# A change to a kernel

A Trainium2 kernel in raw Bass. Each change is traced through the code before it is run; then its result is given, and at the end why.

## The inputs

From the reference program:

~~~python
D_MODEL = 1024
BATCH = 1
SEQ = 512
DEPTH = 2
BRANCH_W = D_MODEL // 2
N_BRANCHES = 3
POOL_WINDOWS = (2, 4, 8, 16)
POOL_GROUPS = 4
POOL_GROUP_W = BRANCH_W // POOL_GROUPS
RET_HEADS = 4
RET_HEAD_DIM = BRANCH_W // RET_HEADS
RET_CHUNK = 128
ROPE_BASE = 10000.0
RWKV_HEAD_DIM = 64
RWKV_HEADS = BRANCH_W // RWKV_HEAD_DIM
RWKV_W_LORA = 64
RWKV_A_LORA = 64
RWKV_SHIFT_W = 3 * BRANCH_W + RWKV_W_LORA + RWKV_A_LORA
IN_SPLIT_SIZES = (BRANCH_W, BRANCH_W, BRANCH_W, BRANCH_W, BRANCH_W, BRANCH_W,
                  RWKV_SHIFT_W, BRANCH_W, N_BRANCHES * D_MODEL)
D_IN = sum(IN_SPLIT_SIZES)
NORM_EPS = 1e-6
RET_NORM_EPS = 1e-5
RWKV_NORM_EPS = 64e-5
D_MIX = D_MODEL
HEAD_DIM = 64
D_SC = D_MIX // 4
D_ATT = D_MIX // 2
D_CC = D_MIX // 4
N_Q_HEADS = D_ATT // HEAD_DIM
N_KV_HEADS = 2
GQA_GROUP = N_Q_HEADS // N_KV_HEADS
SC_WIDTH = 3
CC_WIDTH = 31
WINDOW = 128
BLOCK = 128
ROPE_THETA = 10000.0
D_FF = 2816
LN_EPS = 1e-5
ALPHA = (2.0 * DEPTH) ** 0.25
def setup_inputs(seed=0):
    out = dict(first_inputs(seed))
    for name, value in second_inputs(seed + 1).items():
        if name != "x":
            out[name + "_2"] = value
    return out
def setup_inputs(seed=0):
    import zlib
    import numpy as np
    out = dict(_drawn_inputs(seed))
    spreads = {}
    factors = {'b_ada': 4.332,
     'pool_scale': 3.501,
     'ret_norm_g': 6.714,
     'rwkv_w2': 7.247,
     'rwkv_a0': 7.234,
     'rwkv_k_k': 4.161,
     'rwkv_k_a': 4.036,
     'rwkv_ln_w': 6.194,
     'rwkv_ln_b': 40.415,
     'attn_sink_2': 8.0,
     'cc_conv_b_2': 8.0,
     'cc_ln_g_2': 8.0,
     'cc_ln_b_2': 8.0}
    for name, (base, spread) in spreads.items():
        noise = np.random.default_rng([zlib.crc32(name.encode()), seed]).standard_normal(out[name].shape)
        drawn = base * np.exp(spread * noise) if base else spread * noise
        out[name] = __import__('jax').numpy.asarray(drawn.astype(out[name].dtype))
    for name, factor in factors.items():
        out[name] = (out[name] * factor).astype(out[name].dtype)
    return out
~~~

## The kernel

This version passes the check below. Parts that the changes do not touch are left out, as marked.

~~~python
from contextlib import ExitStack
import itertools
import numpy as np
import concourse.bass as bass
from concourse import mybir
F32 = mybir.dt.float32
FR = mybir.dt.float32r
I32 = mybir.dt.int32
U32 = mybir.dt.uint32
ALU = mybir.AluOpType
ACT = mybir.ActivationFunctionType
AX = mybir.AxisListType
# ... lines 13 to 65 left out
def constants():
# ... lines 67 to 75 left out
    out["misc"] = np.stack([fr[p % 64], sign], 1).astype(np.float32)
# ... lines 77 to 94 left out
    out["reset"] = np.broadcast_to((i % 128 != 0).astype(np.float32), (128, 512)).copy()
    cnt = np.stack([1.0 / np.minimum(i[:16] + 1, w) for w in POOLW]).reshape(-1)
    out["invcnt"] = np.broadcast_to(cnt.astype(np.float32), (128, 64)).copy()
# ... lines 98 to 100 left out
    both = np.stack([np.cos(ang[:64]), np.sin(ang[:64]) * sg[:64]])
# ... lines 102 to 132 left out
        assert key not in self.new, key
# ... lines 134 to 175 left out
class Kernel:
# ... lines 177 to 194 left out
    def col(self, key, j=0):
        c = self.colspec.at[key] + j
        return self.cols[:, c:c + 1]
    def bank(self, key):
        return self.banks[self.bank_of[key]]
# ... lines 200 to 207 left out
    def memory(self):
# ... lines 209 to 220 left out
        self.misc = a("misc", 2)
# ... lines 222 to 232 left out
        self.tmp = [a(f"tmp{i}", 512) for i in range(2)]
# ... lines 234 to 260 left out
        self.qr, self.kr, self.sw = b("qr", 512, c=cw), b("kr", 512, c=cw), b("sw", 512, c=cw)
        self.onat, self.sgr = self.sw, b("sgr", 512, c=cw)
        self.cosr, self.sinr = b("cosr", 512, c=cw), b("sinr", 512, c=cw)
# ... lines 264 to 315 left out
class Lane:
# ... lines 317 to 324 left out
    def up(self, *keys):
        self.n += 1
        for key in keys:
            self.k.marks.put(key, self.name, self.n)
        return self.k.sem(self.name), 1
# ... lines 330 to 335 left out
    def wait_ge(self, *keys):
        if self.serial:
            self.reach(self.name, self.n)
        for key in keys:
            self.reach(*self.k.marks.of(key))
# ... lines 341 to 344 left out
    def load(self, dst, src, key):
        sem = self.k.sem("ld_" + "_".join(map(str, key)))
        self.k.marks.put(key, "ld_" + "_".join(map(str, key)), 16)
        return self.e.dma_start(dst, src).then_inc(sem, 16)
# ... lines 349 to 379 left out
    def steps(self, n=8, mid=None):
        i = self.take()
        for s in range(n):
            if self.paced and s in self.at_steps and self.room():
                self.one()
            if s == n - 1:
                self.spend(i)
            yield
            if mid and s == n // 2 - 1:
                mid()
    def along(self, *ops):
        ops = itertools.chain(*ops)
        for _ in self.steps():
            next(ops, None)
            yield
        drain(ops)
    def now(self, n=8):
        drain(self.steps(n))
# ... lines 398 to 424 left out
ENGINES = ("pe", "dve", "act", "pool")
ALL = lambda name: tuple((name, e) for e in ENGINES)
class TensorE(Lane):
# ... lines 428 to 437 left out
    def bank(self, rota, key):
        slot = rota.take()
        if slot in self.k.slots:
            self.wait_ge(("free", self.k.slots[slot]))
        self.k.slots[slot] = key
        self.k.bank_of[key] = slot
        return self.k.banks[slot]
# ... lines 445 to 483 left out
        for key, p in zip(keys, pieces):
# ... lines 485 to 549 left out
        bank = self.bank(self.ps, ("xT", d))
# ... lines 551 to 586 left out
    def rows(self, l):
        k = self.k
        for i in range(4):
            bank = self.bank(self.ps, ("row", l, i))
            self.wait_ge(("dg", l, i), ("ones",))
            self.e.matmul(bank[:, :], k.ones[:, :], k.tmp[i % 2][:, :], start=True, stop=True).then_inc(*self.up(("row", l, i)))
# ... lines 593 to 595 left out
    def layer_a(self, l, nxt):
# ... lines 597 to 608 left out
        self.at(("ch", l))
# ... lines 610 to 619 left out
    def gate_unit(self, l, n, m):
        yield from self.proj(l, ("bg", l, n, m), 5248 + n * 1024 + m * 128, self.side3 if n else self.pool3)
    def pool(self, l):
        k = self.k
        for g in range(5):
            if 0 < g < 4:
                yield from self.proj(l, ("pu", l, g), g * 128, self.pool3)
            elif g:
                yield from self.gate_unit(l, 0, 0)
# ... lines 629 to 636 left out
    def branch(self, l, n, gates):
# ... lines 638 to 642 left out
        for m2 in range(4):
            for m in (2 * m2, 2 * m2 + 1):
                if m >= gates:
                    yield from self.gate_unit(l, n, m)
            yield from self.gemm([("by", l, n, 2 * m2 + i) for i in range(2)], "w_branch", (l, n), 256 * m2, oh, ol,
                                 lambda d: (("oh", l, n, d), ("ol", l, n, d)), rota, nk=4, by_k=n == 2 and m2 == 0)
    def last_gates(self, l):
        for m in range(8):
            yield from self.gate_unit(l, 2, m)
# ... lines 652 to 670 left out
    def retention(self, l):
        k = self.k
        for h in range(5):
            if h < 4:
                yield from self.proj(l, ("rqk", l, h, 0), 1024 + h * 128, self.side3)
            else:
                yield from self.gate_unit(l, 1, 0)
            if h:
                self.retain(l, h - 1)
            if h < 4:
                yield from self.proj(l, ("rqk", l, h, 1), 1536 + h * 128, self.side3)
            else:
                yield from self.gate_unit(l, 1, 1)
# ... lines 684 to 691 left out
            if h < 4:
                for j in range(4):
                    bank = self.bank(self.side3, ("rs", l, h, j))
                    self.wait_ge(("rot", l, h, 0), ("rot", l, h, 1))
# ... lines 696 to 702 left out
        bank = self.bank(self.side3, ("ro", l, h))
# ... lines 704 to 746 left out
        bank = self.bank(self.small3, key)
# ... lines 748 to 764 left out
        both = lambda p, q: k.AR[q:q + 64, p * 1024:(p + 1) * 1024].rearrange("p (two n) -> p two n", two=2)[:, :, cs]
# ... lines 766 to 773 left out
        bank = self.bank(self.ps, ("ct", at))
# ... lines 775 to 822 left out
        bank = self.bank(self.ps, ("cy", at, 5))
# ... lines 824 to 829 left out
        bank = self.bank(self.ps, ("cW", at))
# ... lines 831 to 838 left out
        bank = self.bank(self.ps, ("cw", at, 5))
# ... lines 840 to 846 left out
        bank = self.bank(self.ps, ("cS", at))
# ... lines 848 to 865 left out
        bank = self.bank(self.ps, ("cY", at))
# ... lines 867 to 886 left out
        bank = self.bank(self.ps, ("cT", (l, c, g)))
# ... lines 888 to 994 left out
        bank = self.bank(self.ps, ("qt", l, t))
# ... lines 996 to 999 left out
        bank = self.bank(self.ps, ("kt", l, a))
# ... lines 1001 to 1014 left out
        bank = self.bank(self.norm1, ("cm", l))
# ... lines 1016 to 1020 left out
        bank = self.bank(self.norm1, ("cv", l))
# ... lines 1022 to 1041 left out
        bank = self.bank(self.rows_rota, ("aot", l, nb))
# ... lines 1043 to 1082 left out
class VectorE(Lane):
    at_steps = (2, 6)
    norm_steps = (54, 60, 63, 64, 66, 71)
    def tt(self, o, a, b, op):
        return self.e.tensor_tensor(o, a, b, op)
    def ts(self, o, a, s1, s2, op0, op1=None):
        return self.e.tensor_scalar(o, a, s1, s2, op0) if op1 is None else self.e.tensor_scalar(o, a, s1, s2, op0, op1)
# ... lines 1090 to 1099 left out
    def program(self):
# ... lines 1101 to 1112 left out
        for t in range(4):
            self.wait_ge(("xr", ("A", 0), t))
            self.ts(k.xs[:, t * 1024:(t + 1) * 1024], k.x_tile(t), k.stat[:, 4 + t:5 + t], None, ALU.mult).then_inc(
# ... lines 1116 to 1122 left out
    def complements(self):
        k = self.k
        for l in range(DEPTH):
            for to, name, n in ((0, "mu_r", 13), (13, "k_a", 4)):
                c = k.colspec.at[(name, l)]
                self.ts(k.less[l][:, to:to + n], k.cols[:, c:c + n], -1.0, 1.0, ALU.mult, ALU.add).then_inc(*self.up(("less", l, to)))
    def angles(self):
# ... lines 1130 to 1134 left out
        self.wait_ge(("misc",))
        self.ts(pos, pos, k.misc[:, 0:1], None, ALU.mult).then_inc(*self.up())
# ... lines 1137 to 1142 left out
        for i, off in enumerate((0.25, 0.0)):
            ang = (k.cosr, k.sinr)[i][:, :]
            self.wait_ge()
            self.ts(turns, pos, float(1 / (2 * np.pi)), off, ALU.mult, ALU.add).then_inc(*self.up())
            yield
            self.wait_ge()
            self.ts(turns, turns, big, None, ALU.add).then_inc(*self.up())
            self.wait_ge()
            self.ts(turns, turns, big, None, ALU.subtract).then_inc(*self.up())
# ... lines 1152 to 1162 left out
            self.ts(ang, ang, float(off * 2 * np.pi), pi, ALU.add, ALU.min).then_inc(*self.up())
            self.wait_ge()
            self.ts(ang, ang, -pi, None, ALU.max).then_inc(*self.up(("ang", i)))
# ... lines 1166 to 1211 left out
    def rows(self, l):
        k = self.k
        for i in range(4):
            c = 16 + 4 * i if i < 2 else 4 * i - 8
            self.wait_ge(("ident",), *([("row", l, i - 2)] if i > 1 else []))
            self.tt(V4(k.tmp[i % 2]), k.ident[:, :].unsqueeze(1).broadcast_to([128, 4, 128]),
# ... lines 1218 to 1226 left out
    def layer_a(self, l, nxt):
# ... lines 1228 to 1238 left out
        self.at(("ch", l))
# ... lines 1240 to 1262 left out
    def gate_unit(self, l, n, m):
        yield from self.steps()
    def pool(self, l):
# ... lines 1266 to 1268 left out
        for g in range(5):
            if g:
                yield from self.steps()
            if g:
                self.wait_ge(("pd", l, g - 1))
                self.stt(sg, k.bank(("pd", l, g - 1))[:, :], k.col(("pool_scale", l), g - 1), sg, ALU.mult, ALU.mult).then_inc(
                    *self.up(("pm", l, g - 1), ("free", ("pd", l, g - 1))))
                self.lower(HALF(k.ol, g - 1), sg, HALF(k.oh, g - 1), [("oh", l, 0, g - 1)], [("ol", l, 0, g - 1)])
            if g == 4:
                break
            src, n, i, w = u, 1, 0, POOLW[g]
            while n < w:
                dst = s[i]
                self.wait_ge(("puc", l, g))
                self.tt(dst[:, n:512], src[:, n:512], src[:, 0:512 - n], ALU.add).then_inc(*self.up())
                self.wait_ge()
                self.e.tensor_copy(dst[:, 0:n], src[:, 0:n]).then_inc(*self.up())
                src, n, i = dst, 2 * n, 1 - i
            dd = s[i]
            self.wait_ge(("wcnt",), *([("pd", l, g - 1)] if g else []))
            self.stt(dd, src, 1.0 / w, u, ALU.mult, ALU.subtract).then_inc(*self.up())
            self.wait_ge()
            self.tt(dd[:, 0:16], src[:, 0:16], k.wcnt[:, g * 16:(g + 1) * 16], ALU.mult).then_inc(*self.up())
            self.wait_ge()
            self.tt(dd[:, 0:16], dd[:, 0:16], u[:, 0:16], ALU.subtract).then_inc(*self.up(("pdd", l, g)))
            if g:
                yield from self.steps()
            self.wait_ge(("pzs", l, g))
            self.tt(sg, k.bank(("pz", l, g))[:, :], sg, ALU.mult).then_inc(*self.up(("free", ("pz", l, g))))
    def branch(self, l, n, gates):
        left = ()
        for m2 in range(4):
            for m in (2 * m2, 2 * m2 + 1):
                if m >= gates:
                    yield from self.along(left)
                    left = ()
            pair = self.out_pair(l, 3) if n == 2 and m2 == 0 else iter(())
            next(pair, None)
            yield from self.along(pair)
            left = self.gated(l, n, m2)
            if n != 1:
                drain(left)
        self.left = left
        if n == 2:
            k = self.k
            self.lower(HALF(k.ml, 7), HALF(k.mrg, 7), HALF(k.mh, 7), [("mh", l, 7)], [("ml", l, 7)])
    def gated(self, l, n, m2):
        k = self.k
        for m in (2 * m2, 2 * m2 + 1):
            s = HALF(k.sg2, m) if n == 2 else k.tmp[m % 2][:, :]
            acc = HALF(k.mrg, m)
            y = ("by", l, n, m)
            self.wait_ge(y, ("bs", l, n, m))
            self.tt(acc if n == 0 else s, s, k.bank(y)[:, :], ALU.mult).then_inc(
                *self.up(("free", y), *([("bt", l, n, m)] if n == 0 else [])))
            yield
            if n:
                self.wait_ge()
                self.tt(acc, acc, s, ALU.add).then_inc(*self.up(("bt", l, n, m)))
                yield
            if n == 2 and m:
                self.lower(HALF(k.ml, m - 1), HALF(k.mrg, m - 1), HALF(k.mh, m - 1), [("mh", l, m - 1)], [("ml", l, m - 1)])
    def last_gates(self, l):
        for m in range(8):
            yield from self.steps()
    def out_part(self, l):
        for p in range(4):
            yield from self.along(self.out_pair(l, p - 1) if p else self.left)
    def out_pair(self, l, p):
        k = self.k
        y, z, key = HALF(k.KH, p), HALF(k.ogs, p), ("og", l, p)
        self.wait_ge(("ogs", l, p))
        self.tt(z, z, k.bank(key)[:, :], ALU.mult).then_inc(*self.up(("free", key)))
        yield
        self.wait_ge(("cyo", (l, 3, p // 2)))
        self.tt(y, y, z, ALU.mult).then_inc(*self.up(("oy", l, p)))
        for _ in range(4):
            yield
        self.lower(HALF(k.ol, p), y, HALF(k.oh, p), [("oh", l, 2, p)], [("ol", l, 2, p)])
    def rope(self, l, h, j):
        k = self.k
        dst = (k.qr, k.kr)[j][:, :]
# ... lines 1351 to 1363 stand in the diff
        yield
    def retained(self, l):
        k = self.k
        for _ in range(4):
            yield from self.steps()
        self.vs = self.decayed(l)
        next(self.vs)
    def decayed(self, l):
        k = self.k
        for t in range(4):
            key = ("rv", l, t)
            self.wait_ge(key, ("gam",), *ALL(("ch", l)))
            self.tt(V4(HALF(k.vret, t)), V4(k.bank(key)), k.gam[:, 4 * t:4 * t + 4].unsqueeze(2).broadcast_to([128, 4, 128]),
                    ALU.mult).then_inc(*self.up(("rvv", l, t), ("free", key)))
            yield
    def retention(self, l):
        k = self.k
# ... lines 1381 to 1387 stand in the diff
            if h:
                yield from self.along(self.spread(l, h - 1), itertools.islice(q, 1), self.level(l, h - 1), q)
            else:
                yield from self.along(q)
            if h == 4:
                drain(self.finish(l, 3))
            if h < 4:
                yield from self.along(self.finish_and_rope(l, h))
                self.wait_ge(("rgs", l, h))
                self.tt(k.sgr[:, :], k.bank(("rg", l, h))[:, :], k.sgr[:, :], ALU.mult).then_inc(
                    *self.up(("rgz", l, h), ("free", ("rg", l, h))))
                for j in range(4):
                    self.wait_ge(("rs", l, h, j), ("gmask",), *([("ro", l, h - 1)] if h else []))
                    self.tt(k.pt[:, TRI[j]:TRI[j] + 128], k.bank(("rs", l, h, j))[:, 0:128], k.gmask[:, 128:256],
                            ALU.mult).then_inc(*self.up(("rp", l, h, j), *([("free", ("rs", l, h, 3))] if j == 3 else [])))
                    yield
            yield
        self.at(("rd", l))
    def finish(self, l, h):
        k = self.k
        self.wait_ge(("rt", l, h))
        self.stt(k.sgr[:, :], k.bank(("rt", l, h))[:, :], k.col(("ret_g", l), h), k.sgr[:, :], ALU.mult,
                 ALU.mult).then_inc(*self.up(("ry", l, h), ("free", ("rt", l, h))))
        yield
        self.lower(HALF(k.ol, h), k.sgr[:, :], HALF(k.oh, h), [("oh", l, 1, h)], [("ol", l, 1, h)])
        yield
    def finish_and_rope(self, l, h):
        turn = self.rope(l, h, 1)
# ... lines 1416 to 1422 stand in the diff
        yield from turn
    def spread(self, l, h):
        st, ob = self.k.stat, self.k.bank(("ro", l, h))
        for i in range(4):
            self.wait_ge(("ro", l, h))
            self.e.bn_stats(st[:, 16 + 6 * i:22 + 6 * i], ob[:, i * 128:(i + 1) * 128]).then_inc(*self.up())
        yield
        for i in range(4):
            self.wait_ge()
            self.e.bn_aggr(st[:, 2 * i:2 * i + 2], st[:, 16 + 6 * i:22 + 6 * i]).then_inc(
                *self.up(*([("rst", l, h)] if i == 3 else [])))
        yield
    def level(self, l, h):
        k = self.k
        st, ob = k.stat, k.bank(("ro", l, h))
        for i in range(4):
            self.wait_ge(("rr", l, h), *([("rt", l, h - 1)] if h else []))
            self.ts(k.onat[:, i * 128:(i + 1) * 128], ob[:, i * 128:(i + 1) * 128], st[:, 2 * i:2 * i + 1],
                    st[:, 8 + i:9 + i], ALU.subtract, ALU.mult).then_inc(
                *self.up(*([("rn", l, h), ("free", ("ro", l, h))] if i == 3 else [])))
            if i % 2:
                yield
    def shifted(self, key, mu, out, done):
        k = self.k
        self.wait_ge(("ppc", key))
        self.stt(out, k.bank(key)[:, :], mu, k.PP[:, 0:512], ALU.mult, ALU.add).then_inc(*self.up(("pp", key), ("free", key), *done))
    def rwkv(self, l):
        k = self.k
        RT = [x[:, :] for x in k.RT]
        self.shifted(("wa", l), k.less[l][:, 12:13], k.wa[:, :], [("wam", l)])
        yield
        for p in range(4):
            mu = lambda n: k.col((n, l), p)
            sg, cum = RT[0], RT[1]
            self.wait_ge(("wsg", l, p), ("reset", l))
            self.e.tensor_tensor_scan(cum, k.reset[:, :], sg, 0.0, ALU.mult, ALU.add).then_inc(*self.up())
            c4 = cum.rearrange("p (c n) -> p c n", c=4)
            e4 = k.em[:, 16 * p:16 * p + 16]
            self.wait_ge()
            self.e.tensor_copy(e4[:, 12:16], c4[:, :, 63]).then_inc(*self.up())
            self.wait_ge()
            self.tt(e4[:, 8:12], c4[:, :, 127], e4[:, 12:16], ALU.subtract).then_inc(*self.up())
            self.wait_ge()
            self.e.tensor_copy(e4[:, 4:8], c4[:, :, 127]).then_inc(*self.up())
            self.wait_ge()
            self.tt(c4, c4, e4[:, 12:16].unsqueeze(2).broadcast_to([128, 4, 128]), ALU.subtract).then_inc(*self.up())
            self.wait_ge()
            self.tt(sg, cum, sg, ALU.subtract).then_inc(*self.up(("wcum", l, p)))
            E1, E2, E3 = RT[2], RT[1], RT[0]
            r = RT[3]
            self.shifted(("wr", l, p), k.less[l][:, p:p + 1], r, [])
            AR = k.AR[:, p * 1024:(p + 1) * 1024]
            self.wait_ge(("wE", l, p))
            self.tt(AR[:, 512:1024], r, E1, ALU.mult).then_inc(*self.up())
            if p:
                self.now()
            if p and not l:
                next(self.spare, None)
            yield
            self.now()
            if p and not l:
                next(self.spare, None)
            if p:
                yield
            kt = RT[4]
            self.shifted(("wk", l, p), k.less[l][:, 4 + p:5 + p], kt, [])
            a = RT[5]
            kk, q, am = RT[7], RT[6], RT[2]
            self.wait_ge()
            self.ts(kk, kt, mu("k_k"), None, ALU.mult).then_inc(*self.up(("wkk", l, p)))
            if not p:
                yield
            self.now()
            self.wait_ge(("wq", l, p))
            self.ts(k.nq[:, :], k.bank(("wq", l, p))[:, 0:8], 1e-24, None, ALU.max).then_inc(
                *self.up(("wqm", l, p), ("free", ("wq", l, p))))
            self.wait_ge(("wk_a", l, p))
            self.tt(kt, am, kt, ALU.mult).then_inc(*self.up())
            self.wait_ge()
            self.stt(r, r, mu("r_k"), kt, ALU.mult, ALU.mult).then_inc(*self.up(("wrk", l, p)))
# ... lines 1503 to 1534 left out
    def chunk(self, l, c, g):
# ... lines 1536 to 1542 left out
        self.wait_ge(("gmask",), ("m1",), *([] if c or g else ALL(("ch", l))))
# ... lines 1544 to 1612 left out
    def moments(self, l, c, g):
# ... lines 1614 to 1621 left out
        self.ts(hs[:, 0:4], hs[:, 0:4], 1.0 / 64, None, ALU.mult).then_inc(*self.up())
# ... lines 1623 to 1639 left out
        key = ("cT", (l, c, g))
# ... lines 1641 to 1672 left out
    def add(self, l, half, t):
        k = self.k
        tm, key = k.tmp[t % 2][:, :], ("wo", l, half, t)
# ... lines 1676 to 1704 left out
    def ffn(self, l, name, ln, nxt, eps):
# ... lines 1706 to 1709 left out
        for m in range(NFF):
# ... lines 1711 to 1715 left out
            tm = k.tmp[m % 2][:, :]
# ... lines 1717 to 1767 left out
    def mixer(self, l):
# ... lines 1769 to 1771 left out
        self.wait_ge(*ALL(st))
# ... lines 1773 to 1807 left out
    def rope_q(self, l, t):
        k = self.k
        heads = lambda y: y[:, :].rearrange("p (a h n) -> p a h n", a=1, h=8)
        tab = lambda j: k.rtab[:, 128 * t + 64 * j:128 * t + 64 * j + 64].rearrange("p (a h n) -> p a h n", a=1, h=1).broadcast_to(
# ... lines 1812 to 1814 left out
        self.turned_by(o, heads(k.qs), x, tab(0), tab(1))
        self.tt(o, o, heads(k.qs), ALU.add).then_inc(*self.up(("qn", l, t), ("free", ("q", l, t))))
    def rope_k(self, l, a):
        k = self.k
        heads = lambda y: y.rearrange("p (t h n) -> p t h n", t=2, h=2)
        tab = lambda j: k.rtab[:, 256 * a:256 * a + 256].rearrange("p (t c h n) -> p t c h n", t=2, c=2, h=1)[:, :, j, :, :].broadcast_to(
# ... lines 1821 to 1824 left out
        self.turned_by(o, tm, x, tab(0), tab(1))
        self.tt(o, o, tm, ALU.add).then_inc(*self.up(("kn", l, a)))
    def conv_pair(self, l, j):
        k = self.k
        cp = k.ccp[:, :].rearrange("p (j n) -> p j n", j=2)
        yield from self.steps()
        yield from self.steps()
# ... lines 1832 to 1834 left out
    def out_half(self, l):
        for n, _ in enumerate(self.steps(), 1):
# ... lines 1837 to 1839 left out
        yield from self.steps()
# ... lines 1841 to 1843 left out
    def short_conv(self, l):
# ... lines 1845 to 1847 left out
        for j in range(2):
            for n, _ in enumerate(self.steps(), 1):
# ... lines 1850 to 1852 left out
            yield from self.steps()
# ... lines 1854 to 1856 left out
            for n, _ in enumerate(self.steps(), 1):
                self.wait_ge()
                if n == 1:
                    self.ts(z[1], sp[:, j, 0:512], k.col(("sc", l, 0), j), None, ALU.mult).then_inc(*self.up())
# ... lines 1861 to 1868 left out
    def wide_conv(self, l):
        k = self.k
        cp = k.ccp[:, :].rearrange("p (j n) -> p j n", j=2)
        for j in range(2):
            ac = HALF(k.acc, j)
            self.wait_ge()
            self.ts(ac, cp[:, j, 0:512], k.col(("cc", l, 0), j), k.col(("cc_b", l), j), ALU.mult, ALU.add).then_inc(*self.up())
# ... lines 1876 to 1887 left out
        self.ts(z[:, 0:512], k.bank(("cv", l))[:, :], 1e-5, None, ALU.add).then_inc(*self.up(("cve", l), ("free", ("cv", l))))
# ... lines 1889 to 1916 left out
        key = ("aot", l, nb)
        self.lower(v8(k.xl8), k.bank(key)[:, :].rearrange("p (j n) -> p j n", j=4), v8(k.xh8), [("xah", l, nb)],
                   [("free", key)] + ([("xl", l, j) for j in range(2, 6)] if nb == 3 else []))
    def scores(self, l, nb, half, k0, nk):
# ... lines 1921 to 1935 left out
        self.ts(s[:, 4:8], s[:, 0:4], -1.0, None, ALU.mult).then_inc(*self.up())
# ... lines 1937 to 1956 left out
class ScalarE(Lane):
# ... lines 1958 to 1961 left out
    def halve(self, i, n):
        self.wait_raw(n)
        self.wait_ge(*([("used", i - RING)] if i >= RING else []))
        self.e.copy(self.k.halves(i)[0], self.k.raw_unit(n)).then_inc(*self.up(("hi", i)))
    def program(self):
# ... lines 1967 to 1971 left out
        self.e.copy(k.c2[:, :].rearrange("p (d two) -> p d two", two=2)[:, :, 0], k.cact[:, 0:8]).then_inc(*self.up(("c2h",)))
# ... lines 1973 to 2001 left out
    def ada(self, l, blocks):
        k = self.k
        for q in blocks:
# ... lines 2005 to 2009 left out
            self.e.copy(k.gate[0:2, 512:1024], k.bank(key)[0:2, :]).then_inc(*self.up(("adr", l, q), ("free", key)))
# ... lines 2011 to 2013 left out
            self.e.copy(HALF(k.gate, q - 4), k.bank(key)[:, :]).then_inc(*self.up(("gate", l, q - 4), ("free", key)))
            yield
    def rows(self, l):
        k = self.k
        for i in range(4):
            key = ("row", l, i)
            self.wait_ge(key, *([("ol", l - 1, 2, 3)] if l else []))
            self.e.copy(HALF(k.KH, i), k.bank(key)[:, :]).then_inc(*self.up(("rowc", l, i), ("free", key)))
            yield
    def layer_a(self, l, nxt):
# ... lines 2024 to 2027 left out
        for i in used[1:]:
            self.spend(i)
        self.wait_ge(("x", st, 3), *([("xd", t) for t in range(4)] if l else []))
        side = itertools.chain(self.pool(l), self.branch(l, 0, 1))
        mix(self.rwkv(l), whole(side), 37, 18)
        drain(side)
        self.at(("ch", l))
        side = itertools.chain(self.retained(l), weave(itertools.chain(
            self.retention(l), self.last_gates(l), self.branch(l, 1, 2)), self.adas_of(l), 8))
        self.paced = True
        mix(self.chunks(l), side, 132, SIDE[l])
        drain(side)
        self.at(("out", l))
        drain(self.out_part(l))
        self.paced = False
        drain(weave(self.branch(l, 2, 8), self.rows(l + 1) if l + 1 < DEPTH else iter(()), 8))
        self.at(("wo", l))
        self.w_out(l, nxt)
    def gate_unit(self, l, n, m):
        k = self.k
        yield from self.steps()
        key = ("bg", l, n, m)
        if n == 2:
            self.wait_ge(key, *ALL(("rd", l)))
            o = HALF(k.sg2, m)
        else:
            self.wait_ge(key, *([("bt", l, n, m - 2)] if m > 1 else [("bt", l, 0, m + 6)] if n else [("xo", l - 1, 1, 3)] if l else []))
            o = k.tmp[m % 2][:, :]
        self.act(o, k.bank(key)[:, :], ACT.Sigmoid).then_inc(*self.up(("bs", l, n, m), ("free", key)))
    def pool(self, l):
        k = self.k
        u, sg = k.pt1[:, 1024:1536], k.pt1[:, 1536:2048]
        for g in range(5):
            if 0 < g < 4:
                yield from self.steps()
            elif g:
                yield from self.gate_unit(l, 0, 0)
            if g:
                self.wait_ge(("pm", l, g - 1), ("hT", ("A", l), 3, 1) if l else ("xT", 7))
                self.e.copy(HALF(k.oh, g - 1), sg).then_inc(*self.up(("oh", l, 0, g - 1)))
            if g == 4:
                break
            self.wait_ge(("pu", l, g), *([("pdd", l, g - 1)] if g else []))
            self.e.copy(u, k.bank(("pu", l, g))[:, :]).then_inc(*self.up(("puc", l, g), ("free", ("pu", l, g))))
            if g:
                yield from self.steps()
            self.wait_ge(("pz", l, g), *([("ol", l, 0, g - 1)] if g else []))
            self.act(sg, k.bank(("pz", l, g))[:, :], ACT.Sigmoid).then_inc(*self.up(("pzs", l, g)))
    def branch(self, l, n, gates):
        k = self.k
        for m2 in range(4):
            for m in (2 * m2, 2 * m2 + 1):
                if m >= gates:
                    yield from self.gate_unit(l, n, m)
            yield from self.along(self.out_pair(l, 3) if n == 2 and m2 == 0 else ())
            if n == 2:
                for m in (2 * m2, 2 * m2 + 1):
                    self.wait_ge(("bt", l, 2, m), ("cY", (l, 3, 1)))
                    self.e.copy(HALF(k.mh, m), HALF(k.mrg, m)).then_inc(*self.up(("mh", l, m)))
    def last_gates(self, l):
        for m in range(8):
            yield from self.gate_unit(l, 2, m)
    def out_part(self, l):
        k = self.k
        for p in range(4):
            yield from self.along(self.out_pair(l, p - 1) if p else ())
            key = ("og", l, p)
            self.wait_ge(key, *ALL(("rd", l)))
            self.act(HALF(k.ogs, p), k.bank(key)[:, :], ACT.Sigmoid).then_inc(*self.up(("ogs", l, p)))
    def out_pair(self, l, p):
        for _ in range(3):
            yield
        self.wait_ge(("oy", l, p), ("by", l, 1, 7))
        self.e.copy(HALF(self.k.oh, p), HALF(self.k.KH, p)).then_inc(*self.up(("oh", l, 2, p)))
    def retained(self, l):
        if l == 0:
            self.sines(l)
        for _ in range(4):
            yield from self.steps()
    def retention(self, l):
# ... lines 2108 to 2116 stand in the diff
                for j in range(4):
                    if j < 3:
                        key = ("rs", l, h, j)
                        n = 512 - 128 * j
                        self.wait_ge(key, ("rp", l, h, j))
                        self.e.copy(k.pt[:, TRI[j] + 128:TRI[j] + n], k.bank(key)[:, 128:n]).then_inc(
                            *self.up(("rpc", l, h, j), ("free", key)))
                    else:
                        self.mark(("rpc", l, h, j))
                    yield
            else:
# ... lines 2128 to 2133 stand in the diff
            yield
        self.wait_ge(("ry", l, h), *ALL(("ch", l)))
        self.e.copy(HALF(k.oh, h), k.sgr[:, :]).then_inc(*self.up(("oh", l, 1, h)))
    def shifted(self, key, mu, before):
        k = self.k
        self.wait_ge(key, *before)
        self.act(k.PP[:, 1:513], k.bank(key)[:, :], ACT.Identity, scale=mu).then_inc(*self.up(("ppc", key)))
    def rwkv(self, l):
        k = self.k
        RT = [x[:, :] for x in k.RT]
        self.shifted(("wa", l), k.col(("mu_wa", l)), [("pp0", l)])
        self.wait_ge(("wam", l))
        self.act(k.wa[0:64, :], k.wa[0:64, :], ACT.Tanh).then_inc(*self.up(("wat", l)))
        yield
        last = ("wa", l)
        for p in range(4):
            mu = lambda n: k.col((n, l), p)
            sg, cum = RT[0], RT[1]
            key = ("ww", l, p)
            self.wait_ge(key)
            self.act(sg, k.bank(key)[:, :], ACT.Sigmoid, bias=mu("w0")).then_inc(*self.up(("wsg", l, p), ("free", key)))
            e4 = k.em[:, 16 * p:16 * p + 16]
            self.wait_ge(("wcum", l, p))
            self.act(e4[:, 0:4], e4[:, 12:16], ACT.Exp, scale=-KAPPA).then_inc(*self.up())
            self.wait_ge()
            self.act(e4[:, 4:12], e4[:, 4:12], ACT.Exp, scale=-KAPPA).then_inc(*self.up())
            self.wait_ge()
            self.act(RT[2], cum, ACT.Exp, scale=-KAPPA).then_inc(*self.up())
            self.wait_ge()
            self.act(sg, sg, ACT.Exp, scale=-KAPPA).then_inc(*self.up())
            self.wait_ge()
            self.act(cum, cum, ACT.Exp, scale=KAPPA).then_inc(*self.up(("wE", l, p)))
            self.shifted(("wr", l, p), mu("mu_r"), [("pp", last)])
            if p:
                self.now()
            yield
            self.now()
            if p:
                yield
            self.shifted(("wk", l, p), mu("mu_k"), [("pp", ("wr", l, p))])
            key = ("wA", l, p)
            self.wait_ge(key)
            self.act(RT[5], k.bank(key)[:, :], ACT.Sigmoid, bias=mu("a0")).then_inc(*self.up(("wa_", l, p), ("free", key)))
            self.wait_ge(("wkk", l, p))
            self.act(RT[6], RT[7], ACT.Square).then_inc(*self.up(("wsq", l, p)))
            if not p:
                yield
            self.wait_ge(("less", l, 13))
            self.act(RT[2], RT[5], ACT.Identity, bias=k.less[l][:, 13 + p:14 + p], scale=mu("k_a")).then_inc(*self.up(("wk_a", l, p)))
            self.now()
            yield
            yield
            self.shifted(("wv", l, p), mu("mu_v"), [("pp", ("wk", l, p))])
            last = ("wv", l, p)
            for _ in range(5):
                yield
            key = ("wvt", l, p)
            vn = k.VN[:, :].rearrange("p (c q n) -> p c q n", c=4, q=4)[:, :, p, :]
            self.wait_ge(key)
            self.e.copy(vn, k.bank(key)[:, :].rearrange("p (c n) -> p c n", c=4)).then_inc(*self.up(("wvn", l, p), ("free", key)))
            self.wait_ge(("wbc", l, p))
    def sines(self, l):
        k = self.k
        for i, x in enumerate((k.cosr[:, :], k.sinr[:, :])):
            self.wait_ge(("ang", i))
            self.act(x, x, ACT.Sin).then_inc(*self.up(("sin", i)))
    def chunk(self, l, c, g):
        k = self.k
        at, last = (l, c, g), (l, c - 1 + g, 1 - g)
        X, Y, U, V = k.X, k.Y, k.U[:, 0:256], k.U[:, 256:512]
        before = [("cY", last)] if c or g else ALL(("ch", l))
        yield
        key = ("ct", at)
        self.wait_ge(key, *before)
        self.e.copy(V, k.bank(key)[:, 0:256]).then_inc(*self.up(("cv", at, 0), ("free", key)))
        yield
        for lv, n in LEVELS:
            key = ("cy", at, lv)
            self.wait_ge(key, ("cz", l))
            self.e.copy(FOUR_PART(Y[:, 0:256], 0, n), TIGHT(k.bank(key)[:, 0:128], n)).then_inc(*self.up(("cyy", at, lv), ("free", key)))
            if lv in (1, 2):
# ... lines 2215 to 2217 left out
                self.e.copy(o[:, :], k.bank(key)[:, 0:256]).then_inc(*self.up(("cnn", name, at), ("free", key)))
# ... lines 2219 to 2222 left out
        key = ("cy", at, 5)
        self.wait_ge(key)
        self.e.copy(Y[64:128, 0:256], k.bank(key)[64:128, 0:256]).then_inc(*self.up(("cyy", at, 5), ("free", key)))
        key = ("cW", at)
        self.wait_ge(key)
        self.e.copy(Y[:, 256:512], k.bank(key)[:, 0:256]).then_inc(*self.up(("cWW", at), ("free", key)))
        self.wait_ge(("cu", at, 5), *([("cvar", last)] if c or g else []))
        self.e.copy(X[64:128, 0:256], U[64:128, :]).then_inc(*self.up(("cXX", at)))
        yield
        key = ("cw", at, 5)
        self.wait_ge(key)
        self.e.copy(X[0:64, 0:256], k.bank(key)[0:64, 0:256]).then_inc(*self.up(("cX", at), ("free", key)))
        yield
        key = ("cS", at)
        self.wait_ge(key)
        self.e.copy(Y[:, 0:256], k.bank(key)[:, 0:256]).then_inc(*self.up(("cSA", at), ("free", key)))
# ... lines 2239 to 2242 left out
        key = ("cT", (l, c, g))
# ... lines 2244 to 2265 left out
    def turn(self, st, t):
        k = self.k
        for d4 in range(2):
# ... lines 2269 to 2271 left out
            self.e.copy(o(k.hh), k.bank(key)[:, :].rearrange("p (d n) -> p d n", d=4)).then_inc(*self.up(("hh", st, t, d4)))
# ... lines 2273 to 2281 left out
    def ffn(self, l, name, nxt):
# ... lines 2283 to 2286 left out
        for m in range(NFF):
# ... lines 2288 to 2292 left out
            tm = k.tmp[m % 2][:, :]
            key = ("fg", st, m)
            self.wait_ge(key, *([("fl", st, m - 2)] if m > 1 else ALL(st)))
            self.act(tm, k.bank(key)[:, :], ACT.Silu).then_inc(*self.up(("fs", st, m), ("free", key)))
            self.wait_ge(("fm", st, m))
            self.e.copy(HALF(k.fh, m), tm).then_inc(*self.up(("fh", st, m)))
# ... lines 2299 to 2316 left out
    def mixer(self, l):
# ... lines 2318 to 2320 left out
        self.wait_ge(*ALL(st))
# ... lines 2322 to 2354 left out
    def turned_q(self, l, t):
        k = self.k
        q = k.qT[:, :].rearrange("p (n c) -> p n c", n=4)[:, :, t * 128:(t + 1) * 128]
        key = ("qt", l, t)
        self.wait_ge(key)
        self.e.copy(q, k.bank(key)[:, :].rearrange("p (n c) -> p n c", n=4)).then_inc(*self.up(("qT", l, t), ("free", key)))
    def turned_k(self, l, a):
        k = self.k
        key = ("kt", l, a)
        self.wait_ge(key)
        self.e.copy(k.kT[:, 256 * a:256 * a + 256], k.bank(key)[:, 0:256]).then_inc(*self.up(("kT", l, a), ("free", key)))
    def value(self, l, a):
        k = self.k
        key = ("kv", l, a)
        self.wait_ge(key, ("kn", l, a))
        self.e.copy(k.v2[:, 256 * a:256 * a + 256].rearrange("p (t n) -> p t n", t=2),
                    k.bank(key)[:, :].rearrange("p (t c n) -> p t c n", t=2, c=2)[:, :, 1, :]).then_inc(*self.up(("vv", l, a), ("free", key)))
    def conv_pair(self, l, j):
        k = self.k
        key = ("cgt", l, j)
        yield from self.steps()
        self.wait_ge(key, *([("cuu", l, 0)] if j else []))
        self.act(k.t3[0][:, :], k.bank(key)[:, :], ACT.Sigmoid).then_inc(*self.up(("cgs", l, j), ("free", key)))
        yield from self.steps()
    def out_half(self, l):
        yield from self.steps()
        yield from self.steps()
# ... lines 2382 to 2384 left out
    def short_conv(self, l):
        k = self.k
        z = [x[:, :] for x in k.t3]
        for j in range(2):
            yield from self.steps()
            key = ("sc", l, j, 0)
            self.wait_ge(key, ("scz", l, 0) if j else ("cuu", l, 1))
            self.e.copy(z[0], k.bank(key)[:, :]).then_inc(*self.up(("scs", l, j), ("free", key)))
            yield from self.steps()
            yield from self.steps()
            self.wait_ge(("scy", l, j))
            self.e.copy(HALF(k.xh8, j), z[1]).then_inc(*self.up(("xh", l, j)))
    def wide_conv(self, l):
# ... lines 2398 to 2407 left out
        for j in range(2):
# ... lines 2409 to 2412 left out
            self.e.copy(HALF(k.xh8, 6 + j), ac).then_inc(*self.up(("xh", l, 6 + j)))
# ... lines 2414 to 2428 left out
    def copy_ao(self, l, nb):
        k = self.k
        v8 = lambda x: x[:, 1024:3072].rearrange("p (j n) -> p j n", j=4)[:, :, nb * 128:(nb + 1) * 128]
        key = ("aot", l, nb)
        self.wait_ge(key)
        self.e.copy(v8(k.xh8), k.bank(key)[:, :].rearrange("p (j n) -> p j n", j=4)).then_inc(
# ... lines 2435 to 2447 left out
    def values(self, l, nb, half, k0, nk):
# ... lines 2449 to 2451 left out
        def turned(i):
# ... lines 2453 to 2455 left out
            self.e.copy(k.prT[(n0 + i) % 3][:, 0:nk * 128], k.bank(("at", at, i))[:, 0:nk * 128]).then_inc(
# ... lines 2457 to 2464 left out
class Pool(Lane):
# ... lines 2466 to 2471 left out
    def steps(self, n=8, mid=None):
        for s in range(n):
            yield
            if mid and s == n // 2 - 1:
                mid()
# ... lines 2477 to 2496 left out
    def layer_a(self, l, nxt):
# ... lines 2498 to 2512 left out
        self.at(("ch", l))
        self.wait_ge(*ALL(("ch", l)))
        if l:
            self.load(k.cosr[:, :], A["rot"][0], ("rot", l, 0))
            self.load(k.sinr[:, :], A["rot"][1], ("rot", l, 1))
# ... lines 2518 to 2523 left out
        self.wait_ge(*ALL(("out", l)))
# ... lines 2525 to 2528 left out
        if l == DEPTH - 1:
            self.wait_ge(*ALL(("wo", l)))
# ... lines 2531 to 2542 left out
    def last_gates(self, l):
        yield from self.steps(64)
    def branch(self, l, n, gates):
        yield from self.steps(32 + 8 * (8 - gates))
    def retained(self, l):
        yield from self.steps(32)
    def retention(self, l):
        k, st = self.k, self.k.stat
        for h in range(5):
            yield from self.steps(8)
            if h == l == 0:
                self.wait_ge(("sin", 0), ("tab",))
                self.load(k.A["rot"][0], k.cosr[:, :], ("rotd", 0))
                self.load(k.A["rot"][1], k.sinr[:, :], ("rotd", 1))
# ... lines 2557 to 2562 left out
            yield from self.steps(8)
            if h < 4:
                yield from self.steps(12)
# ... lines 2566 to 2568 left out
    def chunk(self, l, c, g):
        for at in [(l, c - 1 + g, 1 - g)] if c or g else []:
            self.root_of(at)
        yield from self.steps(15)
# ... lines 2573 to 2580 left out
    def rows(self, st, l, ln):
        k, A = self.k, self.k.A
        self.at(("pj", st))
        self.wait_ge(*ALL(("pj", st)))
# ... lines 2585 to 2594 left out
    def mixer(self, l):
# ... lines 2596 to 2598 left out
        self.wait_ge(*ALL(st))
# ... lines 2600 to 2608 left out
class Sync(Lane):
# ... lines 2610 to 2622 left out
    def program(self):
# ... lines 2624 to 2636 left out
        self.load(k.misc[:, :], A["misc"], ("misc",))
# ... lines 2638 to 2668 left out
def kernel(**inputs):
# ... lines 2670 to 2687 left out
    def declare(nc, nu):
# ... lines 2689 to 2693 left out
        A["rot"] = nc.dram_tensor("rot", (2, 128, 512), F32, kind="Internal").ap()
# ... lines 2695 to 2702 left out
~~~

## The check

Each version is built for the chip and then run in the instruction-level simulator with its race detector on. The run must end, and the outputs must be finite and agree with the reference within bounds. A version can fail by a data race, a semaphore race, a deadlock, NaN or inf, wrong values, a read of memory that it has not written, or a refusal by the build. The simulator fills memory that was never written with NaN and refuses most reads of bytes that still belong to an earlier tile.

## Change 1, to the kernel above

~~~diff
--- before.py
+++ after.py
@@ -1351,13 +1351,11 @@
         sw = k.tmp[j][:, :]
         key = ("rqk", l, h, j)
         bank = k.bank(key)
-        self.wait_ge(key, *((("rot", l, 0), ("rot", l, 1)) if l else (("sin", 0),)), *ALL(("ch", l)),
+        self.wait_ge(("rsw", l, h, j), *((("rot", l, 0), ("rot", l, 1)) if l else (("sin", 0),)),
                      *([("rs", l, h - 1, 3)] if h else []))
-        self.tt(dst, bank[:, :], k.cosr[:, :], ALU.mult).then_inc(*self.up())
-        yield
-        self.tt(sw[0:64, :], bank[64:128, :], k.sinr[64:128, :], ALU.mult).then_inc(*self.up())
-        yield
-        self.tt(sw[64:128, :], bank[0:64, :], k.sinr[0:64, :], ALU.mult).then_inc(*self.up(("free", key)))
+        self.tt(dst, bank[:, :], k.cosr[:, :], ALU.mult).then_inc(*self.up(("free", key)))
+        yield
+        self.tt(sw, sw, k.sinr[:, :], ALU.mult).then_inc(*self.up())
         yield
         self.wait_ge()
         self.tt(dst, dst, sw, ALU.add).then_inc(*self.up(("rot", l, h, j)))
@@ -1381,7 +1379,7 @@
         if l == 0:
             drain(self.spare)
             self.wait_ge(("sin", 1))
-            self.ts(k.sinr[:, :], k.sinr[:, :], k.misc[:, 1:2], -1.0, ALU.mult, ALU.mult).then_inc(*self.up(("tab",)))
+            self.ts(k.sinr[:, :], k.sinr[:, :], k.misc[:, 1:2], None, ALU.mult).then_inc(*self.up(("tab",)))
         for h in range(5):
             yield from self.along(self.vs if h == 0 else ())
             q = self.rope(l, h, 0) if h < 4 else ()
@@ -1416,7 +1414,6 @@
         if h:
             end = self.finish(l, h - 1)
             yield next(turn)
-            yield
             yield next(end)
             yield from turn
             drain(end)
@@ -2108,9 +2105,9 @@
         k = self.k
         for h in range(5):
             yield from self.steps() if h < 4 else self.gate_unit(l, 1, 0)
-            yield from self.steps() if h < 4 else self.gate_unit(l, 1, 1)
+            yield from self.along(self.halves_of(l, h, 0)) if h < 4 else self.gate_unit(l, 1, 1)
             if h < 4:
-                yield from self.along(self.out_head(l, h - 1) if h else ())
+                yield from self.along(self.halves_of(l, h, 1), self.out_head(l, h - 1) if h else ())
                 key = ("rg", l, h)
                 self.wait_ge(key, *ALL(("ch", l)), *([("ol", l, 1, h - 1)] if h else []))
                 self.act(k.sgr[:, :], k.bank(key)[:, :], ACT.Sigmoid).then_inc(*self.up(("rgs", l, h)))
@@ -2128,6 +2125,13 @@
                 drain(self.out_head(l, 3))
             yield
         self.at(("rd", l))
+    def halves_of(self, l, h, j):
+        k = self.k
+        key, sw = ("rqk", l, h, j), k.tmp[j]
+        self.wait_ge(key, *ALL(("ch", l)), *([("rot", l, h - 1, j)] if h else []))
+        for q in (0, 64):
+            self.e.copy(sw[q:q + 64, :], k.bank(key)[64 - q:128 - q, :]).then_inc(*self.up(*([("rsw", l, h, j)] if q else [])))
+            yield
     def out_head(self, l, h):
         k = self.k
         for _ in range(4):
~~~

### Trace

1. The diff, hunk by hunk.
- Hunk 1, VectorE `rope`: the first wait swaps `key` and `ALL(("ch", l))` for `("rsw", l, h, j)`. `("free", key)` moves to the cos multiply. Two half-partition multiplies out of the bank become one `tt(sw, sw, k.sinr)`. One yield goes.
- Hunk 2, VectorE `retention`: the factor -1.0 on `sinr` is dropped, with `None` as second scalar.
- Hunk 3, `finish_and_rope`: one bare `yield` goes.
- Hunk 4, ScalarE `retention`: `halves_of(l, h, 0)` runs along the k projection; `halves_of(l, h, 1)` runs ahead of `out_head` along the next one.
- Hunk 5, new `halves_of`: two ScalarE copies from bank `("rqk", l, h, j)` into `tmp[j]` with partition halves swapped; mark `("rsw", l, h, j)` on the second.

2. Sign of the sine term. Let s be `misc[:, 1]`, T the table after hunk 2, x the bank.
- Before: T[p] = -s[p]·sin[p], and `sw[0:64] = bank[64:128] * sinr[64:128]`, so row p gets x[p+64]·(-s[p+64])·sin[p+64].
- After: row p gets x[p+64]·s[p]·sin[p].
- The angle comes from `fr[p % 64]`, so sin[p] = sin[p+64]. The two agree when s[p] = -s[p+64], and rows 64:128 give the same condition.
- The definition of `sign` is left out. With s equal on both halves the old code would add the same sign to both halves, which is no rotation, so opposite halves follow from the old code being a rotary embedding.
- Layer 1 reloads `A["rot"][1]`, stored by Pool after `("tab",)`, so it receives the new table. Both layers stay consistent.

3. Operands.
- `ts` with `op1=None` calls `tensor_scalar(o, a, s1, None, op0)`, the form of `self.ts(pos, pos, k.misc[:, 0:1], None, ALU.mult)`: one [128,1] SBUF pointer scalar.
- `tt(sw, sw, k.sinr[:, :])` has two SBUF inputs. The Trainium skill, "VectorE: DVE Perf Modes", says the back end refuses such an instruction when the start partitions differ; both start at 0.
- The copies: q=0 writes `sw[0:64]` from `bank[64:128]`, q=64 writes `sw[64:128]` from `bank[0:64]`, 64×512 each. The Trainium skill, "SBUF — State Buffer", gives each operand its own start address and the instruction one channel count. Starts 0 and 64 with 64 channels fit that. ScalarE may read PSUM and write SBUF.
- No new buffer, so no space grows.

4. The bank, in order. TensorE writes it and marks `key`. ScalarE waits `key` and reads both halves. VectorE waits `rsw`, reads it for cos, then marks `("free", key)`. Can ScalarE and VectorE read the bank together? The Trainium skill, "PSUM — Partial Sum Buffer", counts read against read from two engines as a collision on the same bank and quadrant. `rsw` is a count on ScalarE's lane semaphore: copy q=0 takes one count through `up()`, copy q=64 takes a later one with the mark. Reaching that later count needs both increments, each attached to its copy. VectorE's read therefore starts after both finish, and TensorE's reuse waits `("free", ...)` behind all three reads.

5. `tmp[j]`, writers and readers.
- h=0, l=0, j=0: earlier users are the branch-0 gates (`o = k.tmp[m % 2]`, read in `gated`), drained before `self.at(("ch", l))`. `halves_of` waits `ALL(("ch", l))`. The same wait left `rope`, but `rsw` stands behind it, so the write to `qr`/`kr` is still covered.
- Both halves of `tmp[j]` are written before `tt(sw, sw, ...)` reads them.
- h=1 to 3: the copy waits `("rot", l, h - 1, j)`, the add that last reads `sw`.
- h=4: `gate_unit(l, 1, 0)` writes `tmp[0]` and `gate_unit(l, 1, 1)` writes `tmp[1]`. They wait `("bg", l, 1, m)`, projected on TensorE after the scores of h=3, which wait `("rot", l, 3, 0), ("rot", l, 3, 1)`. The last read of `sw` precedes the sigmoid write.
- Within VectorE, the sine multiply is issued after the `rsw` wait, and the add has `self.wait_ge()` before it. `reach` is left out; the pattern is the lane's own-count wait, unchanged here.

6. Position of the generators. `along` advances one op per step over 8 steps and drains the rest.
- q, trip h=2: `spread` takes steps 1-2, the cos multiply step 3, `level` steps 4-5, then sine 6, add 7. `rope` now has 3 yields, and islice of 1 still takes only the cos multiply.
- ScalarE's q copies sit at steps 1-2 of the same unit.
- k: ScalarE copies at steps 1-2; `out_head` then yields 4 times (3-6) and copies `oh` at step 7, earlier at step 5.
- VectorE: cos 1, `finish` stt 2 (mark `ry`), sine 3, add 4, then `drain(end)` issues `lower` at step 5, which concerns `("oh", l, 1, h-1)`.

7. Does step 5 on VectorE against step 7 on ScalarE close a cycle? `lower` is left out; taken as waiting on `oh`, VectorE stalls until ScalarE reaches step 7.
- ScalarE's path there: `("rqk", l, h, 1)` from TensorE, `("rot", l, h-1, 1)` from an earlier unit, `ry` from VectorE step 2, all issued before VectorE's step 5.
- `steps` may also issue paced work (`self.one()`), with `halve` waiting `("used", i - RING)`. `spend(i)` falls at s=7 on each lane, after ScalarE's step 7 only in VectorE's case.
- Chunk work interleaves through `mix`. A cycle needs ScalarE, before its side step 7, to wait, directly or through another engine, on VectorE work placed after VectorE's side step 5. `mix`, `one`, `room`, `SIDE` and ScalarE's `at_steps` are left out, so this cannot be traced; the printed lines show no such wait.
- Step counts per unit stay at 8 on every lane, as `along` yields once per step.

8. New cross-engine waits. VectorE's `rsw` for q at step 3 (step 1 when h=0) needs ScalarE steps 1-2 of that unit, whose copies wait TensorE's finished projection, `ALL(("ch", l))` and, for h=1 to 3, `("rot", l, h-1, 0)`. For k, VectorE step 1 needs ScalarE's second copy at step 2. For h=0, ScalarE's `sines` ran in `retained`, earlier. For `side3`, the q bank is freed at VectorE step 3 and the k bank at step 1; TensorE's next `bank()` waits only on those marks. The step 1 against step 2 skew carries the same open point about `mix` as step 7.

9. Weighing. The sign works out, the operands are legal, and every new access has an ordering line. The one open possibility is a deadlock from the skewed positions under the unprinted `mix`, which no printed line produces. The riskiest new access is VectorE's read of the `rqk` bank next to ScalarE's two reads, closed by `self.wait_ge(("rsw", l, h, j), ...)`. The version is expected to pass.

Verdict before the run: it passes the check (chance of passing: 66 in 100).

### Result

The version passed the check. It also gave the right result on a Trainium2 chip.

## Why change 1 passed

A near version failed with a data race:

~~~text
PsumBankConflict: PSUM bank conflict (core 0): DVE READ(bank0) and the earlier Activation READ(bank0) both use PSUM bank 0, partitions 0-31, and nothing orders them: the earlier instruction is Activation instruction #156 and engine DVE is only synchronized with Activation instructions through #153.
Prior Instruction I-27965 : ACT TensorCopy out=[dt.float32@tmp0_set+32768:[[512, 64], [1, 512]]] in=[dt.float32@bank0_set:[[512, 64], [1, 512]]]  update:S[act]++1
[cut]
~~~

From that version to this one:

~~~diff
--- before.py
+++ after.py
@@ -1352,10 +1352,9 @@
         key = ("rqk", l, h, j)
         bank = k.bank(key)
-        self.wait_ge(key, *((("rot", l, 0), ("rot", l, 1)) if l else (("sin", 0),)), *ALL(("ch", l)),
+        self.wait_ge(("rsw", l, h, j), *((("rot", l, 0), ("rot", l, 1)) if l else (("sin", 0),)),
                      *([("rs", l, h - 1, 3)] if h else []))
-        self.tt(dst, bank[:, :], k.cosr[:, :], ALU.mult).then_inc(*self.up())
-        yield
-        self.wait_ge(("rsw", l, h, j))
-        self.tt(sw, sw, k.sinr[:, :], ALU.mult).then_inc(*self.up(("free", key)))
+        self.tt(dst, bank[:, :], k.cosr[:, :], ALU.mult).then_inc(*self.up(("free", key)))
+        yield
+        self.tt(sw, sw, k.sinr[:, :], ALU.mult).then_inc(*self.up())
         yield
         self.wait_ge()
~~~

The weak spot is bank `("rqk", l, h, j)`, which now has two readers: ScalarE's two copies in `halves_of` and VectorE's `self.tt(dst, bank[:, :], k.cosr[:, :], ALU.mult)`. The Trainium skill, "PSUM — Partial Sum Buffer", states the deciding rule: two engines on one bank and quadrant at once collide, read against read included. The message agrees with it.

The line that keeps it right is `self.wait_ge(("rsw", l, h, j), ...)` at the head of `rope`. The mark sits on the second copy, and its count needs the increments of both copies, so the cos multiply starts after both finish.

In the near version the first wait named `key`, and `self.wait_ge(("rsw", l, h, j))` came only before the sine multiply. Both engines were released by the same TensorE mark. The message names an Activation copy from `bank0` into `tmp0_set`, 64 partitions by 512, at offset 32768 = 64 × 512: the q=64 copy, which reads partitions 0 to 63 and so the quadrant 0-31. DVE was synchronized only through #153, short of #156. The DVE instruction is cut; it is likely the cos multiply, the only bank read in the near `rope`.

`("free", key)` may sit on the cos multiply because it is now the last of the three reads. The near version on a chip: not run.

The trace in hindsight. Step 4 decided it: it named the read-against-read collision and closed it with the `rsw` wait, the line the near version placed too late. No step that carries the verdict is shown false. Step 7's remark on `spend(i)` is wrong in detail: Pool's printed `steps` calls no `spend`, and ScalarE's own `spend(i)`, at s=7, also comes after its step 7, so it is not so only in VectorE's case. Step 2 rested on the left-out `sign` and inferred opposite halves; the correct values bear that out. Step 3 inferred the legality of the half-swapping copies from the encoding; the build and the chip run settle it. Step 5 rested on the left-out `reach`, and step 7 on an assumption about the left-out `lower`. Steps 7 and 8 left a deadlock open under the left-out `mix`; the simulator run ended and the chip gave the right result, so that cycle was not met in these runs.

To carry over. When a change gives a PSUM bank a second reading engine on the same quadrant, check that one reader's first read of the bank is ordered behind the other's completion, as here by a wait on its mark, not only behind the matmul's mark, and that the bank's free mark sits behind the last of all reads.
